# A change to a kernel

A Trainium2 kernel in raw Bass. Each change is traced through the code before it is run; then its result is given, and at the end why.

## The inputs

From the reference program:

~~~python
D_MODEL = 1024
BATCH = 1
SEQ = 1024
DEPTH = 1
CHUNK = 64
Q_BLOCK = 128
EPS = 1e-6
DA_HEADS = 4
DA_HEAD_DIM = 64
DA_V_DIM = 2 * DA_HEAD_DIM
DA_WIDTH = DA_HEADS * DA_V_DIM
ALIBI_MAX = 8.0
RET_HEADS = 4
RET_QK_DIM = 64
RET_V_DIM = 128
RET_WIDTH = RET_HEADS * RET_V_DIM
MIX_WIDTH = DA_WIDTH + RET_WIDTH
DA_Q_COLS = DA_HEADS * 2 * DA_HEAD_DIM
DA_K_COLS = DA_HEADS * 2 * DA_HEAD_DIM
DA_V_COLS = DA_WIDTH
RET_Q_COLS = RET_HEADS * RET_QK_DIM
RET_K_COLS = RET_HEADS * RET_QK_DIM
RET_V_COLS = RET_WIDTH
RET_G_COLS = RET_WIDTH
IN_COLS = DA_Q_COLS + DA_K_COLS + DA_V_COLS + RET_Q_COLS + RET_K_COLS + RET_V_COLS + RET_G_COLS
MOE_GROUPS = 4
MOE_EXPERTS_PER_GROUP = 8
MOE_EXPERTS = MOE_GROUPS * MOE_EXPERTS_PER_GROUP
MOE_TOP_K = 2
MOE_HIDDEN = 512
MOE_BLOCK = 128
N_MIXERS = 4
D_FF = 4 * D_MODEL
RMS_EPS = 1e-6
CONV_KERNEL = 31
SHORT_CONV = 3
FOX_HEADS = 16
FOX_HEAD_DIM = D_MODEL // FOX_HEADS
GLA_HEADS = 4
GLA_DK = D_MODEL // 2
GLA_DV = D_MODEL
def setup_inputs(seed=0):
    out = dict(first_inputs(seed))
    for name, value in second_inputs(seed + 1).items():
        if name != "x":
            out[name + "_2"] = value
    return out
def setup_inputs(seed=0):
    import zlib
    import numpy as np
    out = dict(_drawn_inputs(seed))
    spreads = {}
    factors = {'da_lambda_q2': 8.0,
     'router_group_b': 4.538,
     'router_expert_b': 3.091,
     'a_b_in_2': 4.532,
     'a_ln_b_2': 5.151,
     'a_b_out_2': 3.086}
    for name, (base, spread) in spreads.items():
        noise = np.random.default_rng([zlib.crc32(name.encode()), seed]).standard_normal(out[name].shape)
        drawn = base * np.exp(spread * noise) if base else spread * noise
        out[name] = __import__('jax').numpy.asarray(drawn.astype(out[name].dtype))
    for name, factor in factors.items():
        out[name] = (out[name] * factor).astype(out[name].dtype)
    return out
~~~

## The kernel

This version passes the check below. Parts that the changes do not touch are left out, as marked.

~~~python
import math
from contextlib import ExitStack
import numpy as np
import concourse.bass as bass
from concourse import mybir
F32 = mybir.dt.float32
F16 = mybir.dt.float16
BF16 = mybir.dt.bfloat16
I32 = mybir.dt.int32
ALU = mybir.AluOpType
ACT = mybir.ActivationFunctionType
AX = mybir.AxisListType
P = 128
S = 1024
D = 1024
TT = S // P
KT = D // P
NH = 4
DH = 64
DV = 128
CHUNK = 64
EPS = 1e-6
NE = 32
NG = 4
EG = NE // NG
HID = 512
DFF = 4 * D
TAPS = 31
LAMBDA_INIT = 0.8 - 0.6 * math.exp(-0.3 * 0)
WS = 64.0
IWS = 1.0 / WS
UC = 512
UK = 4
SLOTS = 4
BLK_MAX = NE + 15
NOVER = BLK_MAX - NE
PAD = TAPS - 1
DENSE_A = 16
def constants():
# ... lines 40 to 52 left out
    ar = lambda n: np.tile(np.arange(n, dtype=np.float64), (P, 1))
# ... lines 54 to 66 left out
RET_COLS = NH * P + NH * DH + NH * P + 2 * DV
M_ID, M_IO, M_IOB = 0, P, 2 * P
M_REV = M_IOB + BLK_MAX + 1
M_TOK = M_REV + NE
M_EPS = M_TOK + TT
M_ONE = M_EPS + 1
MISC_COLS = M_ONE + P
class Chain:
    def __init__(self, engine, sem, base=0):
        self.engine, self.sem, self.n, self.base = engine, sem, 0, base
    def done(self, instruction):
        self.n += 1
        instruction.then_inc(self.sem, 1)
        self.engine.wait_ge(self.sem, self.base + self.n)
def build(nc, a, out):
    with ExitStack() as ctx:
        def sb(name, cols, dt=F32, rows=P):
            return ctx.enter_context(nc.sbuf_tensor(name, [rows, cols], dt))
        def sem(name):
            return ctx.enter_context(nc.semaphore(name))
        H = sb("resid", TT * D)[:, :].rearrange("p (t d) -> p t d", t=TT)
        XTF = sb("xt", 2 * KT * S // 2)
        XH = XTF[:, 0:4096].bitcast(F16).rearrange("p (k t) -> p k t", k=KT)
        XL = XTF[:, 4096:8192].bitcast(F16).rearrange("p (k t) -> p k t", k=KT)
        stage = sb("stage", SLOTS * UK * UC)
        split = sb("split", SLOTS * 2 * UK * UC, F16)
        AR = sb("arena", 12288)
# ... lines 94 to 98 left out
        Z = sb("zone", 2304)
# ... lines 100 to 135 left out
        WORK = AR[:, 8192:12288]
# ... lines 137 to 142 left out
        XG = [XTF[:, 1024 * i:1024 * i + 1024] for i in range(2)]
# ... lines 144 to 147 left out
        YG = [[AR[:, 2048 * i + 1024 * k:2048 * i + 1024 * k + 1024] for k in range(2)] for i in range(4)]
        XO, XOT = XTF[:, 4096:5120], XTF[:, 5120:6144]
# ... lines 150 to 154 left out
        U = AR[:, 0:KT * (PAD + S)].rearrange("p (k t) -> p k t", k=KT)
# ... lines 156 to 165 left out
        xn_rows = nc.dram_tensor("xn_rows", (S, D), F32, kind="Internal").ap()
        y_rows = nc.dram_tensor("y_rows", ((BLK_MAX + 1) * P, D), F32, kind="Internal").ap()
        x2_rows = nc.dram_tensor("x2_rows", (TT, P, D), F32, kind="Internal").ap()
        PS = ctx.enter_context(nc.psum_tensor("ps", [P, 4, 512], F32))
        PT = ctx.enter_context(nc.psum_tensor("pt", [P, 4, 512], F32))
        def tpair(par):
            return PT[:, 2 * par:2 * par + 2, :].rearrange("p b (k c) -> p (b k) c", k=4)
        def wstage(s):
            return stage[:, s * 2048:(s + 1) * 2048] if s < SLOTS else AR[:, (s - 4) * 2048:(s - 3) * 2048]
        def whi(s):
            if s < SLOTS:
                return split[:, s * 4096:s * 4096 + 2048]
            return AR[:, 4096 + (s - 4) * 2048:4096 + (s - 4) * 2048 + 1024].bitcast(F16)
        def wlo(s):
            if s < SLOTS:
                return split[:, s * 4096 + 2048:(s + 1) * 4096]
            return AR[:, 4096 + (s - 4) * 2048 + 1024:4096 + (s - 3) * 2048].bitcast(F16)
        QR = AR[:, 0:2048].rearrange("p (t s) -> p t s", t=2)
        KR = AR[:, 2048:4096].rearrange("p (t s) -> p t s", t=2)
        VR = AR[:, 4096:8192].rearrange("p (t v) -> p t v", t=TT)
        SG = AR[:, 8192:12288].rearrange("p (t v) -> p t v", t=TT)
        Qh, Ql, Kh, Kl = [AR[:, 2048 * i:2048 * i + 2048].bitcast(F16).rearrange("p (h s) -> p h s", h=NH)
                          for i in range(4)]
        V = AR[:, 8192:12288].rearrange("p (t v) -> p t v", t=TT)
# ... lines 190 to 206 left out
        s_rsc = sem("ret_scores")
        s_rm = sem("ret_masked")
        s_rst = sem("ret_state")
        s_ro = sem("ret_out")
        s_rss = sem("ret_std")
# ... lines 212 to 293 left out
        def load_unit(eng, n):
            s, r = n % SLOTS, n // SLOTS
            if r:
                eng.wait_ge(s_wh[s], r)
                eng.wait_ge(s_wo[s], r)
            eng.dma_start(wstage(s), a["w_dense_a"][n]).then_inc(s_wl[s], 16)
        def split_hi(act, n):
            s, r = n % SLOTS, n // SLOTS
            act.wait_ge(s_wl[s], 16 * (r + 1))
            if r:
                g = last_group(n - SLOTS)
                act.wait_ge(s_full[g % 4], g // 4 + 1)
            nc.scalar.activation(whi(s), wstage(s), ACT.Copy, scale=WS).then_inc(s_wh[s], 1)
        def split_lo(dve, n):
            s, r = n % SLOTS, n // SLOTS
            dve.wait_ge(s_wh[s], r + 1)
            nc.vector.scalar_tensor_tensor(out=wlo(s), in0=wstage(s), scalar=WS, in1=whi(s),
                                           op0=ALU.mult, op1=ALU.subtract).then_inc(s_wo[s], 1)
        def product(pe, out_ap, lh, ll, rh, rl, start, stop):
            nc.tensor.matmul(out_ap, lh, rh, start=start, stop=False)
            nc.tensor.matmul(out_ap, lh, rl, start=False, stop=False)
            return nc.tensor.matmul(out_ap, ll, rh, start=False, stop=stop)
        def last_group(n):
            return 8 * (n // 2) + 7 if n < 12 else 62 + (n - 12) // 2
# ... lines 318 to 337 left out
        def norm_stats(act, ch, t):
            ch.done(nc.scalar.activation(junk[:, :], H[:, t, :], ACT.Square, accum_out=ss[:, t:t + 1]))
            nc.scalar.activation(std[:, t:t + 1], ss[:, t:t + 1], ACT.Sqrt, bias=eps, scale=1.0 / D)\
                .then_inc(s_std, 1)
        def xn_wait(dve, r, t):
            n = TT * r + t
            if n >= 2:
                dve.wait_ge(s_tr, n - 1)
        def norm_scale(dve, ch, r, t, nstd):
            dve.wait_ge(s_std, nstd)
            ch.done(nc.vector.reciprocal(rstd[:, t:t + 1], std[:, t:t + 1]))
            xn_wait(dve, r, t)
            nc.vector.scalar_tensor_tensor(out=xn[:, t % 2, :], in0=H[:, t, :], scalar=rstd[:, t:t + 1],
                                           in1=gb[:, :], op0=ALU.mult, op1=ALU.mult).then_inc(s_xn, 1)
        def transposes(pe, r, t, src):
            n = TT * r + t
            pe.wait_ge(s_xn, n + 1)
            if n >= 2:
                pe.wait_ge(s_xl, n - 1)
            for k in range(KT):
                i = nc.tensor.transpose(tpair(t % 2)[:, k, :], src(t, k), ident)
            i.then_inc(s_tr, 1)
        def xt_hi(act, r, t):
            act.wait_ge(s_tr, TT * r + t + 1)
            nc.scalar.activation(XH[:, :, t * P:(t + 1) * P], tpair(t % 2), ACT.Copy).then_inc(s_xh, 1)
        def xt_lo(dve, r, t):
            dve.wait_ge(s_xh, TT * r + t + 1)
            nc.vector.tensor_tensor(XL[:, :, t * P:(t + 1) * P], tpair(t % 2), XH[:, :, t * P:(t + 1) * P],
                                    ALU.subtract).then_inc(s_xl, 1)
        FM = [True, False, False, True, True, False]
        def chunk_groups(c):
            if c == 0:
                return [(4 * th + ft, ft, th) for th in range(2) for ft in range(4)]
            if FM[c]:
                return [(8 * c + 2 * ft + th, ft, th) for ft in range(4) for th in range(2)]
            return [(8 * c + t, 0, t) for t in range(TT)]
        def chunk_dest(c, ft, tk):
            tok = slice(tk * 512, tk * 512 + 512)
            return [lambda: (QR if ft < 2 else KR)[:, ft % 2, tok], lambda: VR[:, tk, :], lambda: SG[:, tk, :],
                    lambda: (Qh[:, ft, tok], Ql[:, ft, tok]), lambda: (Kh[:, ft, tok], Kl[:, ft, tok]), lambda: V[:, tk, :]][c]()
        CHUNK_SCALE = [IWS, IWS, IWS, IWS * DH ** -0.5, IWS, IWS]
        BLOCKS = [(h, i) for h in range(NH) for i in range(TT)]
        NB = len(BLOCKS)
        def aT(par):
            return XTF[:, 4096 + par * 1024:4096 + (par + 1) * 1024].rearrange("p (k q) -> p k q", k=KT)
        def PB(par, m):
            return XTF[:, (2 * par + m) * 1024:(2 * par + m + 1) * 1024]
        def SC(m):
            return PS[:, 2 * m:2 * m + 2, :].rearrange("p b c -> p (b c)")
# ... lines 387 to 392 left out
        BASE = [4, 4, 4, 4, 0, 0]
        def expert_load(sp, kind, e):
            s0 = {"up": 0, "gate": 2, "down": 4}[kind]
            for i in range(2):
                s = s0 + i
                if not (isinstance(e, int) and BASE[s] + e == 0):
                    sp.wait_ge(s_wh[s], BASE[s] + e)
                    sp.wait_ge(s_wo[s], BASE[s] + e)
                src = a["w_" + kind][bass.ds(2 * e + i, 1), :, :].rearrange("o p c -> (o p) c")
                sp.dma_start(wstage(s), src).then_inc(s_wl[s], 16)
        def expert_hi(act, s, e):
            act.wait_ge(s_wl[s], 16 * (BASE[s] + 1) + 16 * e)
            if not (isinstance(e, int) and e == 0):
                act.wait_ge([s_u, s_u, s_g, s_g, s_d[0], s_d[1]][s], e)
            nc.scalar.activation(whi(s), wstage(s), ACT.Copy, scale=WS).then_inc(s_wh[s], 1)
        def expert_lo(dve, s, e):
            dve.wait_ge(s_wh[s], BASE[s] + 1 + e)
            nc.vector.scalar_tensor_tensor(out=wlo(s), in0=wstage(s), scalar=WS, in1=whi(s),
                                           op0=ALU.mult, op1=ALU.subtract).then_inc(s_wo[s], 1)
        def expert_lo_pool(pool, e):
            s = 5
            pool.wait_ge(s_wh[s], BASE[s] + 1 + e)
            pool.sem_inc(s_seen, 1)
            nc.gpsimd.tensor_scalar(wstage(s), wstage(s), WS, None, ALU.mult).then_inc(s_sc, 1)
            pool.wait_ge(s_sc, e + 2)
            nc.gpsimd.tensor_tensor(wlo(s), wstage(s), whi(s), ALU.subtract).then_inc(s_wo[s], 1)
        def expert_product(pe, bank, s0, e, lh, ll, done, between=None):
            for i in range(2):
                s = s0 + i
                if i and between:
                    between()
                pe.wait_ge(s_wo[s], BASE[s] + 1 + e)
                for kk in range(UK):
                    k, c = i * UK + kk, slice(kk * UC, kk * UC + UC)
                    m = product(pe, bank, lh[:, k, :], ll[:, k, :], whi(s)[:, c], wlo(s)[:, c], k == 0, k == KT - 1)
            m.then_inc(done, 1)
        def overflow(eng, body):
            eng.wait_ge(s_slots, 1)
            n = eng.value_load(n_over, min_val=0, max_val=NOVER)
            with eng.If(n > 0):
                with eng.Fori(0, NOVER) as j:
                    with eng.If(j < n):
                        body(j)
        RB = BASE[0] + NE
        def load_b(sp, m):
            s, r = m % SLOTS, RB + m // SLOTS
            sp.wait_ge(s_wh[s], r)
            sp.wait_ge(s_wo[s], r)
            sp.dma_start(wstage(s), a["w_dense_b"][m]).then_inc(s_wl[s], 16)
        def last_group_b(m):
            return 77 + 16 * (m // 4) + m % 4 // 2 * 2 if m < 8 else 110 + (m - 8) // 2
        def hi_b(act, m):
            s, r = m % SLOTS, RB + m // SLOTS
            act.wait_ge(s_wl[s], 16 * (r + 1))
            if m >= SLOTS:
                g = last_group_b(m - SLOTS)
                act.wait_ge(s_full[g % 4], g // 4 + 1)
            nc.scalar.activation(whi(s), wstage(s), ACT.Copy, scale=WS).then_inc(s_wh[s], 1)
        def lo_b(dve, m):
            s, r = m % SLOTS, RB + m // SLOTS
            dve.wait_ge(s_wh[s], r + 1)
            nc.vector.scalar_tensor_tensor(out=wlo(s), in0=wstage(s), scalar=WS, in1=whi(s),
                                           op0=ALU.mult, op1=ALU.subtract).then_inc(s_wo[s], 1)
        def group_b(pe, g, units, feature_major, ft, tk):
            pe.wait_ge(s_free[g % 4], g // 4)
            for ui, m in enumerate(units):
                s, r = m % SLOTS, RB + m // SLOTS
                pe.wait_ge(s_wo[s], r + 1)
                for kk in range(UK):
                    k = ui * UK + kk
                    if feature_major:
                        c = slice(kk * UC + ft * P, kk * UC + ft * P + P)
                        t = slice(tk * 512, tk * 512 + 512)
                        i = product(pe, PS[:, g % 4, :], whi(s)[:, c], wlo(s)[:, c], XH[:, k, t], XL[:, k, t],
                                    k == 0, k == KT - 1)
                    else:
                        c = slice(kk * UC, kk * UC + UC)
                        t = slice(tk * P, tk * P + P)
                        i = product(pe, PS[:, g % 4, :], XH[:, k, t], XL[:, k, t], whi(s)[:, c], wlo(s)[:, c],
                                    k == 0, k == KT - 1)
            i.then_inc(s_full[g % 4], 1)
        RM = RB + 3
        G_MLP = 112 // 4
        NC = DFF // UC
        CONV_DVE = [(k, 0) for k in (0, 2, 3, 5, 6, 7)] + [(k, 1) for k in (0, 2, 3, 5)]
        CONV_ACT = [(1, 0), (1, 1), (4, 0), (4, 1), (7, 1), (6, 1)]
        GATED = [(k, th) for hf in range(2) for th in range(2) for k in range(4 * hf, 4 * hf + 4)]
        def gate_groups(p):
            if p not in (6, 7, 14, 15):
                return 64 + 2 * p, 65 + 2 * p
            return 64 + 2 * (p - p % 2) + p % 2, 66 + 2 * (p - p % 2) + p % 2
        def input_done(k, th):
            return GATED.index((k, th)) + 1
        def conv_in_group(g):
            for p, (k, th) in enumerate(GATED):
                if g in gate_groups(p):
                    return gate_groups(p).index(g), k, th
        def mlp_hi(act, s, c):
            act.wait_ge(s_wl[s], 16 * (RM + 1) + 16 * c)
            if isinstance(c, int) and c == 0:
                g = 110 + s // 2
                act.wait_ge(s_full[g % 4], g // 4 + 1)
            nc.scalar.activation(whi(s), wstage(s), ACT.Copy, scale=WS).then_inc(s_wh[s], 1)
        def mlp_lo(dve, s, c):
            dve.wait_ge(s_wh[s], RM + 1 + c)
            nc.vector.scalar_tensor_tensor(out=wlo(s), in0=wstage(s), scalar=WS, in1=whi(s),
                                           op0=ALU.mult, op1=ALU.subtract).then_inc(s_wo[s], 1)
        def mlp_chunks(eng, body):
            with eng.Fori(0, NC - 1) as c:
                body(c, False)
            body(NC - 1, True)
        def conv_wait(eng, x):
            if x in CONV_ACT:
                eng.wait_ge(s_ca, (TAPS - 1) * (CONV_ACT.index(x) + 1))
            else:
                eng.wait_ge(s_cd, CONV_ENDS.index(x) + 1)
        def HC(k, th):
            return H[:, 4 * th + k // 2, k % 2 * 512:k % 2 * 512 + 512]
        SUM_ORDER = [[0, 1, 2, 3, 4, 5, 6, 7], [0, 1, 2, 3, 4, 5, 7, 6]]
        SUM_PRODUCTS = [1, 1, 1, 1, 10, 2, 2, 2]
        squared = [gb[:, 512 * i:512 * i + 512] for i in range(2)]
        LN_POOL = [(), (2, 5, 7)]
        def ln_wait(eng, k, th):
            if k in LN_POOL[th]:
                eng.wait_ge(s_zp, LN_POOL[th].index(k) + 1)
            else:
                eng.wait_ge(s_z, KT * th + k + 1 - sum(x < k for x in LN_POOL[th]))
        def tap_schedule():
            left, opened, plan = list(CONV_DVE), [[], []], []
            turn = 0
            for p in list(range(len(GATED))) + [None]:
                now = len(GATED) if p is None else p + 1
                room = 10 ** 6 if p is None else TAP_ROOM.get(p, 14)
                taps_ = []
                while len(taps_) < room:
                    for x in [x for x in left if input_done(*x) <= now]:
                        if len(opened[x[1]]) < 3 - x[1]:
                            left.remove(x)
                            opened[x[1]].append((x[0], 0))
                    turn += 1
                    th = 0 if len(opened[0]) >= 2 else 1 if not opened[0] else turn % 2
                    if not opened[th]:
                        th = 1 - th
                    if not opened[th]:
                        break
                    k, j = opened[th].pop(0)
                    taps_.append((k, th, j))
                    if j + 1 < TAPS:
                        opened[th].append((k, j + 1))
                plan.append(taps_)
            return plan
        TAP_ROOM = {5: 12, 13: 12, 6: 5, 14: 5, 7: 10, 15: 3}
        LN_AFTER = 4
        seq = lambda text: [(w[0], int(w[1])) for w in (x.split(":") for x in text.split())]
        MLP_NORM_PE = seq("out:4 tr:0 tr:1 out:5 tr:2 tr:3 out:6 tr:4 out:7 tr:5 tr:6 tr:7")
        MLP_NORM_ACT = seq("stats:0 stats:1 stats:2 stats:3 hi:0 hi:1 stats:4 hi:2 hi:3 stats:5 hi:4 stats:6 hi:5 "
                           "unit:0 stats:7 unit:1 hi:6 hi:7 unit:2 unit:3")
        MLP_NORM_DVE = seq("norm:0 norm:1 out:4 lo:0 norm:2 lo:1 norm:3 out:5 lo:2 norm:4 lo:3 norm:5 out:6 lo:4 "
                           "norm:6 out:7 lo:5 unit:0 norm:7 unit:1 lo:6 lo:7 unit:2 unit:3")
        TAP_PLAN = tap_schedule()
        CONV_ENDS = [(k, th) for part in TAP_PLAN for k, th, j in part if j == TAPS - 1]
        def pairs(body, eng):
            for q in range(2):
                body(q, q, True, False)
            with eng.Fori(1, NE // 2 - 1) as k:
                for q in range(2):
                    body(2 * k + q, q, False, False)
            for q in range(2):
                body(NE - 2 + q, q, False, True)
        def first_dev(u):
            return max(1, 2 * u)
        def second_dev(u):
            return 2 * u + 3 if u < TT - 1 else 2 * TT
        off = [0]
        def work(n, *shape):
            v = WORK[:, off[0]:off[0] + n]
            off[0] += n
            if len(shape) == 2:
                return v.rearrange("p (a b) -> p a b", a=shape[0])
            if len(shape) == 3:
                return v.rearrange("p (a b c) -> p a b c", a=shape[0], b=shape[1])
            return v
        BIG = 1e38
        rL = work(TT * 36, TT, 36)
        rG, rE = rL[:, :, 0:NG], rL[:, :, NG:NG + NE]
        rgm, rgx = work(TT), work(TT)
        rgo = work(TT * NG, TT, NG)
        rex = work(TT * NG, TT, NG)
        rEm = work(TT * NE, TT, NE)
        rtmp = work(TT * NE, TT, NE)
        roh = [work(TT * NE, TT, NE) for _ in range(2)]
        rm = [work(TT), work(TT)]
        rix = work(2 * TT, 2, TT)
        rde, rgs = work(TT), work(TT)
        rM = work(TT * NE // 2).bitcast(BF16).rearrange("p (t e) -> p t e", t=TT)
        rex_t = work(1)
        rcmp = work(NE)
        rexb = work(P // 2).bitcast(BF16)
        rthr = work(8)
        rrank, rbq, rst_ = work(2 * TT, 2, TT), work(2 * TT, 2, TT), work(2 * TT, 2, TT)
        rblk, rpos, rv = work(2 * TT, 2, TT), work(2 * TT, 2, TT), work(2 * TT, 2, TT)
        rc7 = work(2 * TT * 7, 2 * TT, 7)
        rinc = work(NE)
        rov = work((NOVER + 1) * NE, NOVER + 1, NE)
        rbe = work(NOVER + 1)
        off[0] = 2700
        rA = work(2 * TT * P // 2).bitcast(F16).rearrange("p (n c) -> p n c", n=2 * TT)
        rB = junk[:, 0:TT * (BLK_MAX + 1)].bitcast(F16).rearrange("p (n c) -> p n c", n=2 * TT)
        def bc(ap, n):
            return ap.unsqueeze(2).to_broadcast([P, ap.shape[1], n])
        def router(dve, ch):
            V_ = nc.vector
            io, iob = misc[:, M_IO:M_IO + P], misc[:, M_IOB:M_IOB + BLK_MAX + 1]
            rev = misc[:, M_REV:M_REV + NE]
            tok = misc[:, M_TOK:M_TOK + TT]
            dve.wait_ge(s_lg, 1)
            ch.done(V_.scalar_tensor_tensor(
                out=rL, in0=PS[:, 0, 0:TT * 36].rearrange("p (t c) -> p t c", t=TT), scalar=IWS,
                in1=rb.unsqueeze(1).to_broadcast([P, TT, 36]), op0=ALU.mult, op1=ALU.add))
            ch.done(V_.tensor_reduce(rgm, rG, AX.X, ALU.max))
            ch.done(V_.tensor_tensor(rex, rG, bc(rgm, NG), ALU.subtract))
            V_.tensor_scalar(rgo, rex, 0.0, None, ALU.is_ge).then_inc(s_rd, 1)
            dve.wait_ge(s_rd, 1)
            ch.done(V_.tensor_tensor(rgo, rgo, rev[:, NE - NG:NE].unsqueeze(1).to_broadcast([P, TT, NG]), ALU.mult))
            ch.done(V_.tensor_reduce(rgx, rgo, AX.X, ALU.max))
# ... lines 618 to 717 left out
            def body(e, q, first, last):
                expert_load(sp, "up", e)
                if first and q == 0:
                    expert_load(sp, "down", e)
                if not (last and q):
                    expert_load(sp, "gate", e + 1)
                if not (first and q == 0):
                    expert_load(sp, "down", e)
# ... lines 726 to 759 left out
            def body(c, last):
                for s in range(SLOTS):
                    sp.wait_ge(s_wh[s], RM + c)
                    sp.wait_ge(s_wo[s], RM + c)
                    src = a["w_mlp"][bass.ds(SLOTS * c + s, 1), :, :].rearrange("o p c -> (o p) c")
                    sp.dma_start(wstage(s), src).then_inc(s_wl[s], 16)
# ... lines 766 to 793 left out
            def gather(e, q):
                nc.gpsimd.tensor_copy(idx[q], tok_of[:, bass.ds(e, 1)]).then_inc(s_ix, 1)
                pool.wait_ge(s_ix, e + 1)
                pool.sem_inc(s_seen, 1)
                pool.indirect_dma_start(out=XG[q], out_offset=None, in_=xn_rows,
                                        in_offset=bass.IndirectOffsetOnAxis(ap=idx[q], axis=0))\
                    .then_inc(s_gx[q], 16)
            def store(e, q):
                pool.wait_ge(s_y[0], e + 1)
                pool.wait_ge(s_y[1], e + 1)
                dst = y_rows[bass.ds(e * P, P), :]
                pool.dma_start(dst, y[q]).then_inc(s_ys[q], 16)
# ... lines 806 to 810 left out
            def body(e, q, first, last):
                if not last:
                    pool.wait_ge(s_xt, e + 2)
                    gather(e + 3, 1 - q)
                if not (first and q == 0):
                    store(e - 1, 1 - q)
                if not last:
                    expert_lo_pool(pool, e + 1)
# ... lines 819 to 861 left out
        def _(act):
# ... lines 863 to 910 left out
            def t_evac(b):
                par = b % 2
                act.wait_ge(s_at, b + 1)
                if b >= 2:
                    act.wait_ge(s_ao, b - 1)
                n = min(4, BLOCKS[b][1] + 1)
                nc.scalar.activation(aT(par)[:, 0:n, :], tpair(0)[:, 0:n, :], ACT.Copy).then_inc(s_aea, 1)
            def o_evac(b):
                h, i = BLOCKS[b]
                act.wait_ge(s_ao, b + 1)
                nc.scalar.activation(H[:, i, h * DV:(h + 1) * DV], PT[:, 2 + b % 2, 0:DV], ACT.Copy,
                                     scale=rows_rec[:, 2 * b:2 * b + 1])
                nc.scalar.activation(gb[:, b % 8 * DV:b % 8 * DV + DV], PT[:, 2 + b % 2, 0:DV],
                                     ACT.Square, scale=rows_rec[:, 2 * b:2 * b + 1],
                                     accum_out=ssA[:, h * TT + i:h * TT + i + 1]).then_inc(s_aoe, 1)
            for b in range(NB + 2):
                if b < NB:
                    W = P * (BLOCKS[b][1] + 1)
# ... lines 929 to 963 left out
            def xe_hi(e, q):
                act.wait_ge(s_xt, e + 1)
                nc.scalar.activation(xeh[q], tpair(0), ACT.Copy).then_inc(s_xeh, 1)
# ... lines 967 to 1022 left out
            def gated(g):
                i, k, th = conv_in_group(g)
                p = GATED.index((k, th))
                if p >= 2 and i == 0:
                    act.wait_ge(s_cu, p - 1)
                act.wait_ge(s_full[g % 4], g // 4 + 1)
                dst, fn = ((av, ACT.Identity), (sv, ACT.Sigmoid))[i]
                nc.scalar.activation(dst[p % 2], PS[:, g % 4, :], fn, bias=b_in[:, 8 * i + k:8 * i + k + 1],
                                     scale=IWS).then_inc(s_free[g % 4], 1)
# ... lines 1032 to 1048 left out
            def products(most, inputs=len(GATED)):
                for _ in range(most):
                    if todo and input_done(*CONV_ACT[todo[0][0]]) <= inputs:
                        product_tap(*todo.pop(0))
# ... lines 1053 to 1063 left out
            def squares(x):
                k, th = x
                while x in CONV_ACT and todo and todo[0][0] <= CONV_ACT.index(x):
                    products(1)
                conv_wait(act, x)
                q = KT * th + SUM_ORDER[th].index(k)
                if q >= 2:
                    act.wait_ge(s_st, q - 1)
                nc.scalar.activation(squared[q % 2], HC(k, th), ACT.Square).then_inc(s_sq, 1)
# ... lines 1073 to 1091 left out
            for m, k in enumerate(SUM_ORDER[0]):
                squares((k, 0))
                products(SUM_PRODUCTS[m])
            silus(0, 1)
            while todo:
# ... lines 1097 to 1132 left out
        def _(dve):
# ... lines 1134 to 1192 left out
            def update(n):
                dve.wait_ge(s_ro, n + 1)
                if n == 0:
                    nc.vector.tensor_copy(state, PT[:, n % 2, 256:512]).then_inc(s_rst, 1)
                else:
                    ch.done(nc.vector.tensor_tensor(state, state, cdec, ALU.mult))
                    nc.vector.tensor_tensor(state, PT[:, n % 2, 256:512], state, ALU.add).then_inc(s_rst, 1)
            def mix(n):
                dve.wait_ge(s_rss, n + 1)
                ch.done(nc.vector.reciprocal(rst4, std4))
                for h in range(NH):
                    hs = slice(h * DV, (h + 1) * DV)
                    i = nc.vector.scalar_tensor_tensor(
                        out=H[:, n, 512 + h * DV:512 + (h + 1) * DV], in0=PT[:, 2 + n % 2, hs],
                        scalar=rst4[:, h:h + 1], in1=SG[:, n, hs], op0=ALU.mult, op1=ALU.mult)
                i.then_inc(s_rmix, 1)
# ... lines 1209 to 1218 left out
            for b in range(NB + 1):
                if b:
                    q, i = b - 1, BLOCKS[b - 1][1]
                    W = P * (i + 1)
# ... lines 1223 to 1229 left out
                if b < NB:
                    W = P * (BLOCKS[b][1] + 1)
# ... lines 1232 to 1281 left out
            def xe_lo(e, q):
                dve.wait_ge(s_xeh, e + 1)
                nc.vector.tensor_tensor(xel[q], tpair(0), xeh[q], ALU.subtract).then_inc(s_xel, 1)
# ... lines 1285 to 1320 left out
            def over(j):
                dve.wait_ge(s_os, j + 1)
                nc.vector.tensor_tensor(sO, PS[:, 0, :], sO, ALU.mult).then_inc(s_og, 1)
                dve.wait_ge(s_og, j + 1)
                dve.wait_ge(s_ou, 6 * j + 4)
                nc.vector.tensor_tensor(hO, PS[:, 1, :], sO, ALU.mult).then_inc(s_oh, 1)
# ... lines 1327 to 1390 left out
            def out_tile(t, part):
                if part == 0:
                    dve.wait_ge(s_x[t], 48)
                    dve.wait_ge(s_bo, 16)
                    ch.done(nc.vector.tensor_tensor(H[:, t, :], H[:, t, :], bo, ALU.add))
                g, c = 96 + 2 * t + part, slice(part * 512, part * 512 + 512)
                dve.wait_ge(s_full[g % 4], g // 4 + 1)
                nc.vector.scalar_tensor_tensor(out=H[:, t, c], in0=PS[:, g % 4, :], scalar=IWS, in1=H[:, t, c],
                                               op0=ALU.mult, op1=ALU.add).then_inc(s_free[g % 4], 1)
            def layer_norm(th):
                hs = slice(th * 512, th * 512 + 512)
                dve.wait_ge(s_st, KT * (th + 1))
                ch.done(nc.vector.tensor_scalar(mean[:, hs], PT[:, 2 * th, :], 1.0 / D, None, ALU.mult))
                ch.done(nc.vector.tensor_tensor(var[:, hs], mean[:, hs], mean[:, hs], ALU.mult))
                nc.vector.scalar_tensor_tensor(out=var[:, hs], in0=PT[:, 2 * th + 1, :], scalar=1.0 / D,
                                               in1=var[:, hs], op0=ALU.mult, op1=ALU.subtract).then_inc(s_va, 1)
                mine = [k for k in range(KT) if k not in LN_POOL[th]]
                centred = {}
                def centre(k):
                    nc.vector.tensor_tensor(HC(k, th), HC(k, th), mean[:, hs], ALU.subtract).then_inc(s_dve, 1)
                    ch.n += 1
                    centred[k] = ch.n
                for k in mine[0:2]:
                    centre(k)
                dve.wait_ge(s_rd2, th + 1)
                nc.vector.reciprocal(rdev[:, hs], rdev[:, hs]).then_inc(s_rv, 1)
                dve.wait_ge(s_rv, th + 1)
                for k in range(KT + 2):
                    if k in mine:
                        dve.wait_ge(s_dve, centred[k])
                        nc.vector.tensor_tensor(HC(k, th), HC(k, th), rdev[:, hs], ALU.mult).then_inc(s_z, 1)
                        if mine.index(k) + 2 < len(mine):
                            centre(mine[mine.index(k) + 2])
                    if k >= 2:
                        q = KT * th + k - 2
                        dve.wait_ge(s_ch, q + 1)
                        nc.vector.tensor_tensor(XL[:, k - 2, hs], silu[q % 3], XH[:, k - 2, hs], ALU.subtract)\
                            .then_inc(s_cl, 1)
            rest = list(TAP_PLAN[-1])
            while any(th == 0 for _, th, _ in rest):
                tap(*rest.pop(0))
            for _ in range(LN_AFTER):
                tap(*rest.pop(0))
            layer_norm(0)
            for i in range(TT):
                for _ in range(7):
                    if rest:
                        tap(*rest.pop(0))
                out_tile(i // 2, i % 2)
            while rest:
                tap(*rest.pop(0))
            layer_norm(1)
            dve.wait_ge(s_gain, 80)
            for what, t in MLP_NORM_DVE:
                if what == "out":
                    out_tile(t, 0)
                    out_tile(t, 1)
                elif what == "norm":
                    norm_scale(dve, ch, 4, t, 4 * TT + 2 + t)
                elif what == "lo":
                    xt_lo(dve, 4, t)
                else:
                    mlp_lo(dve, t, 0)
            def body(c, last):
                for j in range(9):
                    if j < 8:
                        dve.wait_ge(s_free[j % 4], G_MLP + 6 * c + j // 4 + 1)
                        nc.vector.tensor_tensor(relu2[j % 2], relu[j % 2], relu[j % 2], ALU.mult).then_inc(s_relu, 1)
                    if j:
                        h = j - 1
                        dve.wait_ge(s_mh, 8 * c + j)
                        dve.wait_ge(s_relu, 8 * c + j)
                        nc.vector.tensor_tensor(HTl[:, h % 4, (h // 4) * 512:(h // 4) * 512 + 512], relu2[h % 2],
                                                HTh[:, h % 4, (h // 4) * 512:(h // 4) * 512 + 512], ALU.subtract)\
                            .then_inc(s_ml, 1)
                if not last:
                    for s in (0, 1):
                        mlp_lo(dve, s, c + 1)
                for j in range(8, 24):
                    t, n = (j - 8) // 2, j % 2
                    hs = slice(n * 512, n * 512 + 512)
                    dve.wait_ge(s_full[j % 4], G_MLP + 6 * c + j // 4 + 1)
                    nc.vector.scalar_tensor_tensor(out=H[:, t, hs], in0=PS[:, j % 4, :], scalar=IWS, in1=H[:, t, hs],
                                                   op0=ALU.mult, op1=ALU.add).then_inc(s_free[j % 4], 1)
                if not last:
                    for s in (2, 3):
                        mlp_lo(dve, s, c + 1)
            mlp_chunks(dve, body)
        @block.tensor
        def _(pe):
            pe.wait_ge(s_misc, 16)
            from_xn = lambda t, k: xn[:, t % 2, k * P:(k + 1) * P]
            for t in range(TT // 2):
                transposes(pe, 0, t, from_xn)
            def chunk(c):
                gs = chunk_groups(c)
                for g, ft, tk in gs:
                    if c == 0:
                        pe.wait_ge(s_xl, TT if tk else TT // 2)
                    group(pe, g, (2 * c, 2 * c + 1), FM[c], ft, tk)
                    if g < TT // 2:
                        transposes(pe, 0, TT // 2 + g, from_xn)
                if c == 0:
                    pe.wait_ge(s_const, 16 * 8)
            for c in range(3):
                chunk(c)
            for b in range(4):
                pe.wait_ge(s_free[b], 6)
            def scores(n):
                par, blk = n % 2, slice(n * P, (n + 1) * P)
                if n >= 2:
                    pe.wait_ge(s_rm, n - 1)
                    pe.wait_ge(s_rst, n - 1)
                for h in range(NH):
                    t, r = h // 2, slice(DH * (h % 2), DH * (h % 2) + DH)
                    nc.tensor.matmul(PS[:, 2 * par + h % 2, t * P:(t + 1) * P], KR[r, t, blk], QR[r, t, blk],
                                     start=True, stop=True)
                for t in range(2):
                    i = nc.tensor.transpose(PT[:, par, t * P:(t + 1) * P], KR[:, t, blk], ident)
                i.then_inc(s_rsc, 1)
            def outputs(n):
                par = n % 2
                pe.wait_ge(s_rm, n + 1)
                if n:
                    pe.wait_ge(s_rst, n)
                for h in range(NH):
                    t, r0 = h // 2, DH * (h % 2)
                    nc.tensor.matmul(PT[r0:r0 + DH, par, 256 + t * DV:256 + (t + 1) * DV], ktok[par][:, h * DH:(h + 1) * DH],
                                     VR[:, n, h * DV:(h + 1) * DV], start=True, stop=True)
                if n >= 2:
                    pe.wait_ge(s_rmix, n - 1)
                for h in range(NH):
                    t, j = h // 2, 2 * (h % 2) + h // 2
                    o = PT[:, 2 + par, h * DV:(h + 1) * DV]
                    i = nc.tensor.matmul(o, sT[par][:, j * P:(j + 1) * P], VR[:, n, h * DV:(h + 1) * DV],
                                         start=True, stop=n == 0)
                    if n:
                        i = nc.tensor.matmul(o, qd[par][:, h * P:(h + 1) * P], state[:, t * DV:(t + 1) * DV],
                                             start=False, stop=True)
                i.then_inc(s_ro, 1)
            for n in range(TT + 1):
                if n < TT:
                    scores(n)
                if n:
                    outputs(n - 1)
            for c in range(3, 6):
                if c == 3:
                    pe.wait_ge(s_rm, TT)
                    pe.wait_ge(s_rst, TT)
                    pe.wait_ge(s_rmix, TT)
                chunk(c)
            for b in range(4):
                pe.wait_ge(s_free[b], 12)
            def att_scores(b):
                h, i = BLOCKS[b]
                W = P * (i + 1)
                qs = slice(i * P, (i + 1) * P)
                for m in range(2):
                    r = slice(m * DH, (m + 1) * DH)
                    if b:
                        pe.wait_ge(s_ae, 2 * (b - 1) + m + 1)
                    for c0 in range(0, W, 512):
                        n = min(512, W - c0)
                        o = SC(m)[:, c0:c0 + n]
                        diag = c0 + n == W
                        ks = slice(c0, c0 + n)
                        nc.tensor.matmul(o, Qh[r, h, qs], Kh[r, h, ks], start=True, stop=False)
                        nc.tensor.matmul(o, Qh[r, h, qs], Kl[r, h, ks], start=False, stop=False)
                        nc.tensor.matmul(o, Ql[r, h, qs], Kh[r, h, ks], start=False, stop=False)
                        j = nc.tensor.matmul(o, pos_q[:, h, :], pos_k[:, S - W + c0:S - W + c0 + n],
                                             start=False, stop=not diag)
                        if diag:
                            j = nc.tensor.matmul(SC(m)[:, W - P:W], identb, corr[:, h, :], start=False, stop=True)
                    j.then_inc(s_as, 1)
            def att_transposes(b):
                i = BLOCKS[b][1]
                pe.wait_ge(s_aa, b + 1)
                if b:
                    pe.wait_ge(s_aea, b)
                    pe.wait_ge(s_aed, late(b))
                for k in range(i + 1):
                    j = nc.tensor.transpose(tpair(0)[:, k, :], PB(b % 2, 0)[:, k * P:(k + 1) * P], ident)
                j.then_inc(s_at, 1)
            def late(b):
                return sum(1 for q in range(b) if BLOCKS[q][1] >= 4)
            def att_out(b):
                h, i = BLOCKS[b]
                pe.wait_ge(s_aea, b + 1)
                pe.wait_ge(s_aed, late(b + 1))
                if b >= 2:
                    pe.wait_ge(s_aoe, b - 1)
                for k in range(i + 1):
                    j = nc.tensor.matmul(PT[:, 2 + b % 2, 0:DV], aT(b % 2)[:, k, :], V[:, k, h * DV:(h + 1) * DV],
                                         start=k == 0, stop=k == i)
                j.then_inc(s_ao, 1)
            for b in range(NB + 2):
                if b < NB:
                    att_scores(b)
                if 1 <= b <= NB:
                    att_transposes(b - 1)
                if b >= 2:
                    att_out(b - 2)
            mixed = lambda t, k: xn[:, t % 2, k * P:(k + 1) * P] if k < 4 else H[:, t, k * P:(k + 1) * P]
            for t in range(2):
                transposes(pe, 1, t, mixed)
            for t in range(TT + 2):
                if t < TT:
                    pe.wait_ge(s_xl, TT + t + 1)
                    for c in range(2):
                        g = 48 + 2 * t + c
                        group(pe, g, (12 + 2 * c, 13 + 2 * c), False, 0, t)
                        if g < 51:
                            for u in range(2):
                                transposes(pe, 1, 2 * (g - 47) + u, mixed)
                if t >= 2:
                    transposes(pe, 2, t - 2, from_xn)
            pe.wait_ge(s_rws, 1)
            pe.wait_ge(s_xl, 3 * TT)
# ... lines 1609 to 1611 left out
                for k in range(KT):
                    tk, c = slice(t * P, (t + 1) * P), slice(k * 36, k * 36 + 36)
                    i = product(pe, PS[:, 0, t * 36:(t + 1) * 36], XH[:, k, tk], XL[:, k, tk], rwh[:, c], rwl[:, c],
                                k == 0, k == KT - 1)
            i.then_inc(s_lg, 1)
            pe.wait_ge(s_rt, 1)
            for t in range(TT):
                for j in range(t + 1):
                    nc.tensor.matmul(PS[:, 1, t * NE:(t + 1) * NE], tri if j == t else onesb, rM[:, j, :],
                                     start=j == 0, stop=j == t)
            for j in range(TT):
                i = nc.tensor.matmul(PS[0:NE, 2, 0:1], rM[:, j, :], onesb[:, 0:1], start=j == 0, stop=j == TT - 1)
            i.then_inc(s_rp, 1)
            pe.wait_ge(s_rt, 2)
            nc.tensor.matmul(PS[:, 3, 0:NE], rexb[0:NE, :], tri[0:NE, 0:NE], start=True, stop=True)
            nc.tensor.matmul(PS[:, 3, NE:2 * NE], rexb[0:NE, :], tri[0:NE, 0:NE], start=True, stop=False)
            nc.tensor.matmul(PS[:, 3, NE:2 * NE], rexb[0:NE, :], identb[0:NE, 0:NE], start=False, stop=True)\
                .then_inc(s_rp, 1)
            pe.wait_ge(s_rt, 3)
            for n in range(2 * TT):
                i = nc.tensor.matmul(PS[:, 0, 0:BLK_MAX + 1], rA[:, n, :], rB[:, n, :],
                                     start=n == 0, stop=n == 2 * TT - 1)
            i.then_inc(s_rp, 1)
            def x_transposes(e, q):
                pe.wait_ge(s_gx[q], 16 * (e // 2 + 1) if isinstance(e, int) else 8 * (e - q) + 16)
                if not (isinstance(e, int) and e == 0):
                    pe.wait_ge(s_xel, e)
                for k in range(KT):
                    i = nc.tensor.transpose(tpair(0)[:, k, :], XG[q][:, k * P:(k + 1) * P], ident)
                i.then_inc(s_xt, 1)
            pe.wait_ge(s_slots, 1)
            for q in range(2):
                x_transposes(q, q)
            pe.wait_ge(s_xel, 1)
            expert_product(pe, PS[:, 0, :], 2, 0, xeh[0], xel[0], s_g)
            def h_transposes(e, very_first):
                pe.wait_ge(s_h, e + 1)
                if not very_first:
                    pe.wait_ge(s_hl, e)
                for k in range(4):
                    i = nc.tensor.transpose(PS[:, 3, k * P:(k + 1) * P], hbuf[:, k * P:(k + 1) * P], ident)
                i.then_inc(s_ht, 1)
            def body(e, q, first, last):
                if not (first and q == 0):
                    pe.wait_ge(s_h, e)
                expert_product(pe, PS[:, 2, :], 0, e, xeh[q], xel[q], s_u)
                if not (last and q):
                    if not (first and q == 0):
                        pe.wait_ge(s_t, e)
                    pe.wait_ge(s_xel, e + 2)
                    expert_product(pe, PS[:, 1 - q, :], 2, e + 1, xeh[1 - q], xel[1 - q], s_g,
                                   between=lambda: h_transposes(e, first and q == 0))
                else:
                    h_transposes(e, False)
                if not last:
                    x_transposes(e + 2, q)
                pe.wait_ge(s_hl, e + 1)
                for i in range(2):
                    s = 4 + i
                    pe.wait_ge(s_wo[s], BASE[s] + 1 + e)
                    if not (first and q == 0):
                        pe.wait_ge(s_y[i], e)
                    for k in range(UK):
                        c = slice(k * UC, k * UC + UC)
                        m = product(pe, PT[:, 2 + i, :], hTh[:, k, :], hTl[:, k, :], whi(s)[:, c], wlo(s)[:, c],
                                    k == 0, k == UK - 1)
                    m.then_inc(s_d[i], 1)
            pairs(body, pe)
            def over(j):
                for c in (s_h, s_t, s_hl, s_xel, s_y[0], s_y[1]):
                    pe.wait_ge(c, NE)
                pe.wait_ge(s_ox, 16 * j + 16)
                for k in range(KT):
                    i = nc.tensor.transpose(tpair(0)[:, k, :], XO[:, k * P:(k + 1) * P], ident)
                i.then_inc(s_ot, 1)
                pe.wait_ge(s_oc, 2 * j + 1)
                for u in range(6):
                    pe.wait_ge(s_ow, 96 * j + 16 * u + 16)
                    if u == 4:
                        pe.wait_ge(s_oh, j + 1)
                        for k in range(4):
                            i = nc.tensor.transpose(PS[:, 3, k * P:(k + 1) * P], hO[:, k * P:(k + 1) * P], ident)
                        i.then_inc(s_ot, 1)
                        pe.wait_ge(s_oc, 2 * j + 2)
                    for kk in range(UK):
                        c = slice(kk * UC, kk * UC + UC)
                        if u < 4:
                            k = u % 2 * UK + kk
                            i = nc.tensor.matmul(PS[:, u // 2, :], XOT[:, k * P:(k + 1) * P], wO[:, c],
                                                 start=k == 0, stop=k == KT - 1)
                        else:
                            i = nc.tensor.matmul(PT[:, u - 2, :], hOT[:, kk * P:(kk + 1) * P], wO[:, c],
                                                 start=kk == 0, stop=kk == UK - 1)
                    i.then_inc(s_ou, 1)
                pe.wait_ge(s_oy, j + 1)
            overflow(pe, over)
            for t in range(TT // 2):
                transposes(pe, 3, t, from_xn)
            for c in (s_h, s_t, s_hl):
                pe.wait_ge(c, NE)
            for g in range(64, 96):
                i, k, th = conv_in_group(g)
                pe.wait_ge(s_xl, 3 * TT + (TT if th else TT // 2))
                u = 4 * (k // 4) + 2 * i
                group_b(pe, g, (u, u + 1), True, k % 4, th)
                if g < 68:
                    transposes(pe, 3, TT // 2 + g - 64, from_xn)
            ones = misc[:, M_ONE:M_ONE + P]
            def sums(th):
                for n, k in enumerate(SUM_ORDER[th]):
                    conv_wait(pe, (k, th))
                    nc.tensor.matmul(PT[:, 2 * th, :], ones, HC(k, th), start=n == 0, stop=n == KT - 1)
                    pe.wait_ge(s_sq, KT * th + n + 1)
                    nc.tensor.matmul(PT[:, 2 * th + 1, :], ones, squared[n % 2], start=n == 0, stop=n == KT - 1)\
                        .then_inc(s_st, 1)
            def out_groups(t):
                pe.wait_ge(s_cl, KT if t < TT // 2 else 2 * KT)
                for c in range(2):
                    group_b(pe, 96 + 2 * t + c, (8 + 2 * c, 9 + 2 * c), False, 0, t)
            sums(0)
            for t in range(TT // 2):
                out_groups(t)
            sums(1)
            for what, t in MLP_NORM_PE:
                if what == "out":
                    out_groups(t)
                else:
                    transposes(pe, 4, t, from_xn)
            def body(c, last):
                for j in range(8):
                    th, ft = j // 4, j % 4
                    if j % 4 == 0:
                        pe.wait_ge(s_xl, 4 * TT + (th + 1) * TT // 2)
                    pe.wait_ge(s_free[j % 4], G_MLP + 6 * c + j // 4)
                    for s in range(2):
                        pe.wait_ge(s_wo[s], RM + 1 + c)
                        for kk in range(UK):
                            k = s * UK + kk
                            cs = slice(kk * UC + ft * P, kk * UC + ft * P + P)
                            ts = slice(th * 512, th * 512 + 512)
                            i = product(pe, PS[:, j % 4, :], whi(s)[:, cs], wlo(s)[:, cs], XH[:, k, ts], XL[:, k, ts],
                                        k == 0, k == KT - 1)
                    i.then_inc(s_full[j % 4], 1)
                for j in range(8, 24):
                    t, n = (j - 8) // 2, j % 2
                    s = 2 + n
                    pe.wait_ge(s_free[j % 4], G_MLP + 6 * c + j // 4)
                    pe.wait_ge(s_wo[s], RM + 1 + c)
                    pe.wait_ge(s_ml, 8 * c + (4 if t < 4 else 8))
                    ts = slice(t * P, (t + 1) * P)
                    for k in range(UK):
                        cs = slice(k * UC, k * UC + UC)
                        i = product(pe, PS[:, j % 4, :], HTh[:, k, ts], HTl[:, k, ts], whi(s)[:, cs], wlo(s)[:, cs],
                                    k == 0, k == UK - 1)
                    i.then_inc(s_full[j % 4], 1)
            mlp_chunks(pe, body)
def unit_layout(w):
    k, n = w.shape
    u = w.reshape(k // (UK * P), UK, P, n // UC, UC).transpose(3, 0, 2, 1, 4)
    return u.reshape(-1, P, UK * UC)
def by_channel(v):
    return v.reshape(-1, P).T
def expert_layout(w):
    return np.concatenate([unit_layout(v) for v in w])
def kernel(**inputs):
    import concourse.bacc as _bacc
    from concourse.bass_utils import run_bass_kernel_spmd as _run
    f = {k: np.ascontiguousarray(v) for k, v in inputs.items()}
    w_in = unit_layout(f["w_in"][0])
    order = [3, 4, 5, 0, 1, 2]
    w_ai = unit_layout(f["a_w_in_2"][0])
    NCH = DFF // UC
    w_a = np.concatenate([w_in[2 * c:2 * c + 2] for c in order] + [unit_layout(f["w_out"][0])])
    arrays = {
        "x": f["x"].reshape(TT, P, D),
        "gains": np.concatenate([f["attn_norm_g"], f["ffn_norm_g"], f["final_norm_g"][None], f["mix_norm_2"],
                                 f["mlp_norm_2"], f["a_b_out_2"]]),
        "lambdas": np.concatenate([f["da_lambda_q1"], f["da_lambda_k1"], f["da_lambda_q2"], f["da_lambda_k2"]]),
        "subln_g": f["da_subln_g"],
        "w_dense_a": w_a,
        "router_w": np.concatenate([f["router_group_w"][0], f["router_expert_w"][0]], axis=1)
        .reshape(KT, P, NG + NE).transpose(1, 0, 2).reshape(P, -1),
        "router_b": np.concatenate([f["router_group_b"], f["router_expert_b"]], axis=1),
        "conv_tables": np.concatenate([
            f["a_conv_w_2"][0].reshape(TAPS, KT, P).transpose(2, 1, 0).reshape(P, -1),
            by_channel(f["a_conv_b_2"]), by_channel(f["a_ln_g_2"]), by_channel(f["a_ln_b_2"]),
            by_channel(f["a_b_in_2"])], axis=1),
        "w_dense_b": np.concatenate([w_ai[0:2], w_ai[4:6], w_ai[2:4], w_ai[6:8], unit_layout(f["a_w_out_2"][0])]),
        "w_mlp": np.concatenate([unit_layout(f["mlp_w1_2"][0]).reshape(NCH, 2, P, UK * UC),
                                 unit_layout(f["mlp_w2_2"][0]).reshape(2, NCH, P, UK * UC).transpose(1, 0, 2, 3)],
                                axis=1).reshape(-1, P, UK * UC),
        "w_gate": expert_layout(f["expert_w_gate"][0]),
        "w_up": expert_layout(f["expert_w_up"][0]),
        "w_down": expert_layout(f["expert_w_down"][0]),
        **constants(),
    }
    nc = _bacc.Bacc("TRN2", target_bir_lowering=False, num_devices=1)
    sent, aps = {}, {}
    for name, value in arrays.items():
        value = np.ascontiguousarray(value)
        sent["in_" + name] = value
        aps[name] = nc.dram_tensor("in_" + name, value.shape, mybir.dt.from_np(value.dtype),
                                   kind="ExternalInput").ap()
    out = nc.dram_tensor("out_0", (S, D), F32, kind="ExternalOutput").ap()
    build(nc, aps, out)
    r = _run(nc, [sent], core_ids=[0])
    return r.results[0]["out_0"].reshape(1, S, D)
~~~

## The check

Each version is built for the chip and then run in the instruction-level simulator with its race detector on. The run must end, and the outputs must be finite and agree with the reference within bounds. A version can fail by a data race, a semaphore race, a deadlock, NaN or inf, wrong values, a read of memory that it has not written, or a refusal by the build. The simulator fills memory that was never written with NaN and refuses most reads of bytes that still belong to an earlier tile. The race detector takes semaphore waits and drains, with what follows from them, as order. Queue order serves between TensorE's matmuls and transposes, except in the row-tile case below; on another engine it does not order a compute instruction's write after an earlier compute instruction's read, whatever the distance. It also counts as data races, when nothing orders them, two engines on one PSUM bank and 32-partition quadrant, reads included; two matmuls from different row tiles of one tiling mode into one bank and quadrant; and two Pool instructions in which different Q7 cores both read or both write the same 16 partitions, the cores being counted from each operand's start partition. A wait on an engine's compute instruction covers its earlier compute instructions. Most reads of SBUF or PSUM bytes last written under another tensor's name are refused, padding included.

## Change 1, to the kernel above

~~~diff
--- before.py
+++ after.py
@@ -509,7 +509,7 @@
         def HC(k, th):
             return H[:, 4 * th + k // 2, k % 2 * 512:k % 2 * 512 + 512]
         SUM_ORDER = [[0, 1, 2, 3, 4, 5, 6, 7], [0, 1, 2, 3, 4, 5, 7, 6]]
-        SUM_PRODUCTS = [1, 1, 1, 1, 10, 2, 2, 2]
+        SUM_PRODUCTS = [2, 3, 3, 3, 3, 3, 3, 3]
         squared = [gb[:, 512 * i:512 * i + 512] for i in range(2)]
         LN_POOL = [(), (2, 5, 7)]
         def ln_wait(eng, k, th):
@@ -1500,7 +1500,6 @@
                 par, blk = n % 2, slice(n * P, (n + 1) * P)
                 if n >= 2:
                     pe.wait_ge(s_rm, n - 1)
-                    pe.wait_ge(s_rst, n - 1)
                 for h in range(NH):
                     t, r = h // 2, slice(DH * (h % 2), DH * (h % 2) + DH)
                     nc.tensor.matmul(PS[:, 2 * par + h % 2, t * P:(t + 1) * P], KR[r, t, blk], QR[r, t, blk],
@@ -1714,8 +1713,8 @@
                 pe.wait_ge(s_xl, 3 * TT + (TT if th else TT // 2))
                 u = 4 * (k // 4) + 2 * i
                 group_b(pe, g, (u, u + 1), True, k % 4, th)
-                if g < 68:
-                    transposes(pe, 3, TT // 2 + g - 64, from_xn)
+                for t in {64: (4,), 65: (5, 6), 66: (7,)}.get(g, ()):
+                    transposes(pe, 3, t, from_xn)
             ones = misc[:, M_ONE:M_ONE + P]
             def sums(th):
                 for n, k in enumerate(SUM_ORDER[th]):
~~~

### Trace

1. Hunks, in order.
 - `SUM_PRODUCTS` goes from [1,1,1,1,10,2,2,2] to [2,3,3,3,3,3,3,3]. It sets how many ACT product taps follow each `squares((k, 0))`.
 - `scores(n)` loses `pe.wait_ge(s_rst, n - 1)`. It touches PS banks 2·par and 2·par+1 and PT bank par.
 - In the gated loop, transposes of round 3 move. Tile 4 stays after group 64, tiles 5 and 6 follow 65, and tile 7 follows 66 (before: 4, 5, 6, 7 after 64 to 67). It touches PT through `tpair`, and s_xn, s_xl, s_tr.

2. Hunk 1. The old list sums to 19 and the new one to 23. `products(most)` pops from `todo` only while it is non-empty, and `while todo:` runs the rest later. `squares` also drains what a CONV_ACT target needs before `conv_wait`: (1,0) is index 0 and (4,0) index 2, so `todo[0][0] <= index` forces those taps whatever the list says. No tap is lost or doubled; only ACT's interleaving moves. `product_tap` is left out, so its waits on its consumer cannot be traced. Nothing printed turns this into a fault.

3. Hunk 2, what the removed wait covered. PE loop: `scores(n)`, then `outputs(n - 1)`. So the order is scores(0), scores(1), outputs(0), scores(2), outputs(1), scores(3), outputs(2), and so on to scores(7), outputs(6), outputs(7).
 For n=2, par=0: `nc.tensor.transpose(PT[:, par, t * P:(t + 1) * P], ...)` writes PT bank 0, columns 0 to 255, on all partitions.
 outputs(0) has just written PT bank 0, columns 256 to 511, and its last matmul increments s_ro to 1. On DVE, `update(0)` waits `s_ro` ≥ 1 and copies `PT[:, n % 2, 256:512]`, bank 0 again, then increments s_rst to 1. The old wait held scores(2) for exactly that value.

4. Does the remaining `pe.wait_ge(s_rm, n - 1)` order it? At n=2 it asks for s_rm ≥ 1. But outputs(0) already waited `s_rm` ≥ n+1 = 1 before its matmuls, and update(0) starts only after those matmuls finish. So the wait is met before update(0) can begin and orders nothing about it. The body that increments s_rm (masked) is left out, but this argument rests only on the value: whichever instruction raised it to 1, outputs(0) has already waited for that value.

5. Could another PE wait serve? outputs(1) has `pe.wait_ge(s_rst, n)` = 1, but it is issued after scores(2). outputs(0) has no s_rst wait (`if n:`). The s_rmix wait first occurs at outputs(2). None lies between outputs(0) and the transposes of scores(2).
 Middle trip n=5, par=1: outputs(3) waited s_rst ≥ 3 and s_rm ≥ 4; scores(5) waits s_rm ≥ 4, already met. update(3) reads PT bank 1 (`tensor_tensor(state, PT[:, 1, 256:512], state, ADD)`) and gives s_rst = 4, which nobody on PE awaits before the transposes.
 Last trip n=7: update(5) reads bank 1 and gives s_rst = 6; scores(7) no longer asks for it. The same hole is on every trip from 2 to 7.

6. Do disjoint columns excuse it? The bytes differ (0 to 255 against 256 to 511), but the Trainium skill's PSUM page says a TensorE write and a VectorE read in one bank and quadrant collide even at disjoint columns. Both accesses cover all four quadrants. The four score matmuls ahead of the transposes give time but no order. This is a PSUM bank race on PT[:, par].

7. Hunk 3. `gate_groups` gives p=0..3 (th=0) groups 64 to 71; th=1 begins at 72, whose wait is `s_xl` ≥ 3·8+8 = 32. All of tiles 4 to 7 are transposed before 72. Groups 64 to 71 need s_xl ≥ 28, tiles 0 to 3.
 Transposes keep their order 4, 5, 6, 7, and each still waits s_xn = n+1 and s_xl = n−1: tile 6 (n=30) waits s_xl ≥ 29, tile 7 (n=31) waits 30. Those protect each `tpair` half. Could this block? Tile 6 now needs `xt_hi(4)` and `xt_lo(4)` before group 66 is issued. A cycle would need ACT or DVE to place them behind the evacuation of group 66 or later. That order is in left-out lines; the printed part shows no cycle.

8. Weighing. The unordered pair, update(n−2)'s DVE read against scores(n)'s transposes in the same PT bank, follows from printed lines alone and is first met at n=2, in the retention phase, well before the code of hunks 1 and 3. Values would likely stay right, as the columns are disjoint, so the detector is what should report it. A hang from hunk 3 is only possible and comes later. The forecast is a data race by PSUM bank conflict.

Verdict before the run: it fails with a data race (chance of passing: 3 in 100).

### Result

The version failed with a data race.

~~~text
PsumBankConflict: PSUM bank conflict (core 0): DVE READ(pt) and the earlier PE WRITE(pt) both use PSUM bank 4, partitions 0-31, and nothing orders them: the earlier instruction is PE instruction #666 and engine DVE is only synchronized with PE instructions through #660.
Prior Instruction I-6381 :  PE Matmult out=[dt.float32@pt_set+128:[[2048, 128], [1, 128]]] in=[dt.float32@misc_set:[[473, 128], [1, 128]], dt.float32@arena_set+3328:[[12288, 128], [1, 128]]] start_tensor_calc=True stop_tensor_calc=True is_transpose=True tile_size=(128, 128) tile_position=(0, 0)  update:S[ret_scores]++1
Current Instruction I-3352 : DVE TensorCopy wait:S[ret_out]>=1 out=[dt.float32@junk_set:[[1024, 128], [1, 256]]] in=[dt.float32@pt_set+256:[[2048, 128], [1, 256]]]  update:S[ret_state]++1
~~~

## Trying a fix

Steps 3 to 6 found it. Bank 4 is bank 0 of `pt`; PE #666 is a transpose of `scores(2)` (`ret_scores`), and the DVE TensorCopy is `update(0)` (`ret_out`>=1). The transposes alone need `s_rst`; the score matmuls write only PS.

~~~diff
--- before.py
+++ after.py
@@ -1505,4 +1505,6 @@
                     nc.tensor.matmul(PS[:, 2 * par + h % 2, t * P:(t + 1) * P], KR[r, t, blk], QR[r, t, blk],
                                      start=True, stop=True)
+                if n >= 2:
+                    pe.wait_ge(s_rst, n - 1)
                 for t in range(2):
                     i = nc.tensor.transpose(PT[:, par, t * P:(t + 1) * P], KR[:, t, blk], ident)
~~~

Waiting for n - 1 puts `update(n - 2)` before the transposes that reuse its PT bank, while the score matmuls still start on `s_rm` alone. The update needs only `outputs(n - 2)`, already issued, so the later wait adds no cycle. The remaining risk is the earlier transposes of tiles 6 and 7: left-out ACT or DVE order could make them hang behind group 66 or 67. A pass is more likely. Chance of passing: 80 in 100.

The patched version passed the check.

The pass confirms the fault and its cure: the moved wait holds the two transposes for `update(n - 2)`, while the four score matmuls go ahead on `s_rm`. The change's wish to have no `s_rst` wait in `scores` is given up only for the transposes. The hang held possible for tiles 6 and 7 rested on left-out ACT and DVE lines; it did not occur. The place of `update` in the DVE order is in left-out lines, so that it needs only `outputs(n - 2)` is not shown by the print. The moved wait still adds no cycle, because the kernel before the change waited for the same value at an earlier place on the same queue. The patched version was not run on a chip.

## Why change 1 failed

The deciding rule is bank × quadrant, not address. The Trainium skill's page "PSUM — Partial Sum Buffer" states it, for disjoint columns too. Before the change, the `s_rst` wait alone kept the DVE read ahead of the next transposes into its bank. That page measures `PSUM_COLLISION` with mostly wrong data for the colliding reader. On a chip, an overlap in time could therefore corrupt `state`; not run there.

The trace in hindsight. The forecast was right, by the right cause. Steps 4 and 5 decided it.

Step 2 is false: "The old list sums to 19". 1+1+1+1+10+2+2+2 is 20; the new 23 is right. Nothing depended on it.

Step 8 is false for a chip: "Values would likely stay right, as the columns are disjoint". Disjoint columns give no protection there.

Step 2 on `product_tap` and step 7 on the ACT and DVE order rested on left-out lines. The patched version keeps both the new `SUM_PRODUCTS` and the moved transposes, and it passed, so neither fails the check there.

To carry over. When a wait is removed before an engine reads or writes a PSUM tile, list every other engine that may still read or write any column of that bank and quadrant. Check that some wait left on the queue, at that place or earlier, needs a value that is reached only after that access has ended, directly or through another engine. A value that had to be reached before that access could start orders nothing.
